# A change to a kernel

A Trainium2 kernel in Tile for eight cores. Each change is traced through the code before it is run; then its result is given, and at the end why.

## The inputs

From the reference program:

~~~python
D_MODEL = 2048
BATCH = 1
SEQ = 256
DEPTH = 1
CTX_LEN = 256
GRID_W = 64
MLA_HEADS = 8
MLA_Q_RANK = 512
MLA_KV_RANK = 512
MLA_NOPE = 128
MLA_ROPE = 64
MLA_V = 128
MLA_QK = MLA_NOPE + MLA_ROPE
ROPE_BASE = 10000.0
Q_BLOCK = 128
DN_HEADS = 8
DN_DK = 128
DN_DV = 128
DN_CONV = 3
DN_CHUNK = 64
FFN_HIDDEN = 5504
FFN_CONV = 3
EPS = 1e-6
IN_SPLITS = (MLA_Q_RANK, MLA_KV_RANK, MLA_ROPE,
             DN_HEADS * DN_DK, DN_HEADS * DN_DK, DN_HEADS * DN_DV, DN_HEADS * DN_DV,
             2 * DN_HEADS, 2 * DN_HEADS, D_MODEL, D_MODEL)
IN_WIDTH = sum(IN_SPLITS)
kernel_name = 'hybrid_mla_gdn_convglu_dit'
_drawn_inputs = setup_float32
def setup_float32(seed: int = 0) -> dict:
    key = jax.random.key(0)
    ks = jax.random.split(key, 32)
    L, D, H = DEPTH, D_MODEL, DN_HEADS
    f32 = jnp.float32
    def nrm(i, shape, scale):
        return jax.random.normal(ks[i], shape, f32) * scale
    def gain(i, n):
        return 1.0 + 0.01 * jax.random.normal(ks[i], (L, n), f32)
    dt = jnp.exp(jax.random.uniform(ks[20], (L, 2, H), f32, math.log(1e-3), math.log(1e-1)))
    dt_bias = dt + jnp.log(-jnp.expm1(-dt))
    a_log = jnp.log(jax.random.uniform(ks[21], (L, 2, H), f32, 1.0, 16.0))
    return {
        'x': nrm(0, (BATCH, SEQ, D), 1.0),
        'c': nrm(1, (BATCH, D), 1.0),
        'ctx': nrm(2, (BATCH, CTX_LEN, D), 1.0),
        'c_ctx': nrm(3, (D,), 1.0),
        'w_ada': nrm(4, (L, D, 6 * D), 0.5 * D ** -0.5),
        'b_ada': nrm(5, (L, 6 * D), 0.01),
        'norm_mix': gain(6, D),
        'w_in': nrm(7, (L, D, IN_WIDTH), D ** -0.5),
        'q_a_norm': gain(8, MLA_Q_RANK),
        'w_q_b': nrm(9, (L, MLA_Q_RANK, MLA_HEADS * MLA_QK), MLA_Q_RANK ** -0.5),
        'kv_a_norm': gain(10, MLA_KV_RANK),
        'w_kv_b': nrm(11, (L, MLA_KV_RANK, MLA_HEADS * (MLA_NOPE + MLA_V)), MLA_KV_RANK ** -0.5),
        'q_norm': gain(12, MLA_QK),
        'k_norm': gain(13, MLA_QK),
        'w_o_mla': nrm(14, (L, MLA_HEADS * MLA_V, D), (MLA_HEADS * MLA_V) ** -0.5),
        'dn_conv': nrm(15, (L, DN_CONV, DN_HEADS * (2 * DN_DK + DN_DV)), DN_CONV ** -0.5),
        'dn_a_log': a_log,
        'dn_dt_bias': dt_bias,
        'dn_o_norm': gain(16, DN_DV),
        'w_o_dn': nrm(17, (L, DN_HEADS * DN_DV, D), (DN_HEADS * DN_DV) ** -0.5),
        'w_out': nrm(18, (L, D, D), D ** -0.5),
        'norm_ffn': gain(19, D),
        'w_ffn_up': nrm(22, (L, D, 2 * FFN_HIDDEN), D ** -0.5),
        'ffn_conv': nrm(23, (L, FFN_CONV, FFN_HIDDEN), FFN_CONV ** -0.5),
        'w_ffn_down': nrm(24, (L, FFN_HIDDEN, D), FFN_HIDDEN ** -0.5),
    }
def setup_float32(seed=0):
    import zlib
    import numpy as np
    out = dict(_drawn_inputs(seed))
    spreads = {}
    factors = {'ctx': 3.594,
     'b_ada': 5.844,
     'norm_mix': 8.0,
     'q_a_norm': 29.332,
     'w_q_b': 4.249,
     'kv_a_norm': 30.094,
     'q_norm': 24.539,
     'k_norm': 28.008,
     'dn_a_log': 2.811,
     'dn_o_norm': 33.951,
     'norm_ffn': 37.729}
    for name, (base, spread) in spreads.items():
        noise = np.random.default_rng([zlib.crc32(name.encode()), seed]).standard_normal(out[name].shape)
        drawn = base * np.exp(spread * noise) if base else spread * noise
        out[name] = jnp.asarray(drawn.astype(out[name].dtype))
    for name, factor in factors.items():
        out[name] = (out[name] * factor).astype(out[name].dtype)
    return out
def setup_inputs():
    return {k: jnp.asarray(v).astype(jnp.bfloat16) for k, v in setup_float32(0).items()}
~~~

## The kernel

This version passes the check below. Parts that the changes do not touch are left out, as marked.

~~~python
import numpy as np
from contextlib import ExitStack
from concourse import mybir, bass
F32 = mybir.dt.float32
F16 = mybir.dt.float16
BF = mybir.dt.bfloat16
I32 = mybir.dt.int32
AF = mybir.ActivationFunctionType
OP = mybir.AluOpType
AX = mybir.AxisListType
GROUP = [list(range(8))]
# ... lines 12 to 23 stand in the diff
def input_shard_spec():
    return {}
def _masks():
    p = np.arange(128)[:, None]
    f = np.arange(128)[None, :]
    q, g = p % 64, np.arange(64)[None, :]
    same = (p // 64) == (f // 64)
    m = {}
    m["ident"] = p == f
# ... lines 33 to 50 left out
def _rope():
    out = np.zeros((128, 2, 2, 64), np.float32)
    inv = 10000.0 ** (-np.arange(16, dtype=np.float32) / 16)
    for t in range(2):
        tok = t * 128 + np.arange(128)
        for half, pos in ((0, tok // 64), (1, tok % 64)):
            ang = pos[:, None].astype(np.float32) * inv[None, :]
# ... lines 58 to 63 left out
def kernel(tc, ins, outs):
    with ExitStack() as es:
        es.enter_context(tc.manual_schedule(engines={mybir.EngineType.SP}))
        _body(tc, ins, outs, es)
def _body(tc, ins, outs, es):
    nc = tc.nc
    V, A, P, G = nc.vector, nc.scalar, nc.tensor, nc.gpsimd
    big = es.enter_context(tc.sbuf_pool(name="big", bufs=1))
    pp = es.enter_context(tc.psum_pool(name="ps", bufs=8))
    def ps(shape, dt=F32):
        t = pp.tile([128, 512], F32, name="ps", tag="ps")
        n = int(np.prod(shape[1:]))
        if dt == F32:
            v = t[:, 0:n]
        else:
            v = t[:].bitcast(dt)[:, 0:n]
        if len(shape) == 3:
            v = v.rearrange("p (a b) -> p a b", a=shape[1])
        elif len(shape) == 4:
            v = v.rearrange("p (a b c) -> p a b c", a=shape[1], b=shape[2])
        return v
# ... lines 85 to 87 left out
    free = [(0, ARENA)]
    live = []
# ... lines 90 to 99 left out
    def alloc(n, end):
        n = (n + 31) // 32 * 32
        small = n <= KB or end >= 90
        for i in (range(len(free) - 1, -1, -1) if small else range(len(free))):
            o, m = free[i]
            if m >= n:
# ... lines 106 to 112 left out
                live.append((end, off, n))
                return off
        raise RuntimeError(f"arena full at stage {stage[0]} for {n}: free {free}, live {sorted(live, key=lambda x: -x[2])[:40]}")
    def enter(n):
        stage[0] = n
        for e in [x for x in live if x[0] < n]:
            live.remove(e)
            release(e[1], e[2])
        for k in [k for k in rot if rot[k][2] < n]:
            del rot[k]
    def T(shape, dt, name=None, tag=None, bufs=1, end=None):
        cnt[0] += 1
        n = int(np.prod(shape[1:])) * (4 if dt in (F32, I32) else 2)
        if end is None:
            end = stage[0] if name is None else ENDS.get(name, 99)
        assert end >= stage[0], (name, end, stage[0])
        if tag is not None:
            if tag not in rot:
                rot[tag] = [[alloc(n, end) for _ in range(bufs)], 0, end]
            offs, i, _ = rot[tag]
            rot[tag][1] = i + 1
            off = offs[i % len(offs)]
        else:
            off = alloc(n, end)
        return big.tile(shape, dt, name=name or f"t{cnt[0]}", offset=off)
    def ag(out, in_, pattern="R p f -> S p R f"):
        with tc.collective(replica_groups=GROUP, shared_outs=[out], sems=1) as cc:
            (r,) = cc.sems
            inc = cc.remote_dma_broadcast_einops(out, in_, remote_sem=r, repeat=pattern)
            cc.wait_inc(r, inc, acquire=[out])
    A.preload_act_table_set("exp_and_others")
    pid = nc.sync.partition_id()
# ... lines 145 to 149 left out
    ddec = nc.inline_tensor(_decay_masks(), name="cdec")
    drope = nc.inline_tensor(_rope(), name="crope")
    crow = T([32, 128], BF, "crow")
    A.dma_start(out=crow[0:16, :], in_=ins["c_ctx"].rearrange("(k p) -> k p", p=128))
    A.dma_start(out=crow[16:32, :], in_=ins["c"][0].rearrange("(k p) -> k p", p=128))
    ncm = sum(mk[n].shape[1] for n in names)
    cm = T([128, ncm], F16, "cm")
    A.dma_start(out=cm[:, 0:128], in_=dmask[:, 0:128])
# ... lines 158 to 161 left out
    vr = T([32, 128], BF, "vr")
    V.memset(vr[:], 0.0)
    A.dma_start(out=vr[0:2, :], in_=ins["norm_mix"][0].rearrange("(k p) -> k p", p=128)[bass.ds(pida * 2, 2), :])
    bada = ins["b_ada"][0].rearrange("(s k p) -> s k p", s=6, p=128)
    for t in range(2):
        A.dma_start(out=vr[2 + 6 * t:8 + 6 * t, :], in_=bada[:, bass.ds(pida * 2 + t, 1), :].rearrange("s k p -> (s k) p"))
    A.dma_start(out=vr[14:16, :], in_=ins["norm_ffn"][0].rearrange("(k p) -> k p", p=128)[bass.ds(pida * 2, 2), :])
    vb = T([128, 544], BF, "vb")
    A.dma_start(out=vb[:, 512:528], in_=ins["dn_a_log"][0].rearrange("d h -> (d h)").partition_broadcast(128))
    A.dma_start(out=vb[:, 528:544], in_=ins["dn_dt_bias"][0].rearrange("d h -> (d h)").partition_broadcast(128))
    vr2 = T([32, 128], BF, "vr2")
    vr3 = T([32, 128], BF, "vr3")
    G.memset(vr3[:], 0.0)
# ... lines 175 to 181 stand in the diff
    xsrc = [ins["ctx"][0][0:128, :], ins["ctx"][0][128:256, :], ins["x"][0][0:128, :], ins["x"][0][128:256, :]]
    for t in range(4):
        SP.dma_start(out=xin[t][:], in_=xsrc[t])
    for kh in range(2):
        for s in range(2):
            SP.dma_start(out=wada1[:, kh * 8:kh * 8 + 8, s, :], in_=wav[:, kh * 8:kh * 8 + 8, s, bass.ds(pid * 256, 256)])
    SP.dma_start(out=cm[:, 128:], in_=dmask[:, 128:])
    idH = M["ident"]
    idF_ = T([128, 128], F32, "idF_")
# ... lines 191 to 193 left out
    for n in ("negLmF", "negLmB", "blk", "sel0", "sel1", "LcF", "LcB"):
        t_ = T([128, M[n].shape[1]], F32, n if n in ENDS else "f" + n)
        G.tensor_copy(t_[:], M[n])
        MF[n] = t_[:]
    idB = T([128, 128], BF, "idB")
    V.tensor_copy(idB[:], idH)
    mh = T([128, 16], F32, "mh")
    G.memset(mh[:], -0.5)
    ones = T([128, 128], F32, "ones")
    G.memset(ones[:], 1.0)
    onesb = T([128, 1], BF, "onesb")
    G.memset(onesb[:], 1.0)
    def rsq(out, in_):
        n = in_.shape[-1]
        G.tensor_tensor(out=out, in0=in_, in1=mh[:, 0:n], op=OP.pow)
    ct32 = T([32, 128], F32, "ct32")
    A.activation(ct32[:], crow[:], AF.Tanh, scale=0.5)
    V.tensor_scalar(out=ct32[:], in0=ct32[:], scalar1=0.5, scalar2=0.5, op0=OP.mult, op1=OP.add)
    csil = T([32, 128], F16, "csil")
    V.tensor_tensor(out=csil[:], in0=ct32[:], in1=crow[:], op=OP.mult)
    pct = ps([128, 32], F16)
    P.transpose(pct, csil[:], M["ident"][0:32, 0:32])
    cT = T([128, 32], F16, "cT")
    V.tensor_copy(cT[:], pct)
    pvt = ps([128, 32], BF)
    P.transpose(pvt, vr[:], idB[0:32, 0:32])
    vT = T([128, 32], F32, "vT")
    V.tensor_copy(vT[:], pvt)
    b1 = T([128, 2], F32, "b1")
    V.tensor_scalar(out=b1[:], in0=vT[:, 3:15:6], scalar1=1.0, scalar2=None, op0=OP.add)
    sst = T([128, 4], F32, "sst")
# ... lines 225 to 232 stand in the diff
        V.tensor_scalar(out=sst[:, t:t + 1], in0=sst[:, t:t + 1], scalar1=1.0 / 2048, scalar2=EPS, op0=OP.mult, op1=OP.add)
        rsq(rx[:, t:t + 1], sst[:, t:t + 1])
        V.tensor_scalar(out=xh[:], in0=xin[t][:], scalar1=rx[:, t:t + 1], scalar2=None, op0=OP.mult)
        for b in range(2):
            pt = ps([128, 8, 128], F16)
            for k in range(8):
                P.transpose(pt[:, k, :], xh[:, (b * 8 + k) * 128:(b * 8 + k + 1) * 128], idH)
            dst = xT[:, b * 8:b * 8 + 8, t * 128:(t + 1) * 128]
            if b == 0:
                V.tensor_copy(dst, pt)
            else:
                A.copy(dst, pt)
    enter(1)
    pads = [[ps([128, 2]) for t in range(2)] for s in range(2)]
    cTv = cT[:].rearrange("p (w k) -> p w k", w=2)
    for kh in range(2):
        for s in range(2):
            for t in range(2):
                for k in range(kh * 8, kh * 8 + 8):
                    P.matmul(pads[s][t], lhsT=wada1[:, k, s, t * 128:(t + 1) * 128], rhs=cTv[:, :, k], start=(k == 0), stop=(k == 15))
    pay1 = T([128, 2, 2, 2], F32, "pay1")
    for t in range(2):
        V.tensor_scalar(out=pay1[:, 0, t, :], in0=pads[1][t], scalar1=b1[:, t:t + 1], scalar2=vT[:, t:t + 1], op0=OP.add, op1=OP.mult)
        V.tensor_scalar(out=pay1[:, 1, t, :], in0=pads[0][t], scalar1=vT[:, 2 + 6 * t:3 + 6 * t], scalar2=None, op0=OP.add)
    ev1 = T([128, 8, 8], F32, "ev1")
    win = ins["w_in"][0].rearrange("(k p) n -> p k n", p=128)
    wdk = T([128, 16, 128], BF, "wdk")
    wtk = T([128, 16, 96], BF, "wtk")
    wlt = T([128, 16, 128], BF, "wlt")
    wdv = T([128, 16, 128], BF, "wdv")
    wdq = T([128, 16, 128], BF, "wdq")
    wz = T([128, 16, 128], BF, "wz")
    wga = T([128, 16, 2, 256], BF, "wga")
    G.tensor_copy(wdk[0:1, :, 0:1], pay1[0:1, 0, 0, 0:1].unsqueeze(1).to_broadcast([1, 16, 1]))
    def ld_win(w_, c0, n, src):
        for kq in range(4):
            SP.dma_start(out=w_[:, kq * 4:kq * 4 + 4, c0:c0 + n], in_=win[:, kq * 4:kq * 4 + 4, bass.ds(src, n)])
    oQ, oK, oV, oZ = 1088, 2112, 3136, 4160
    oDA, oGA, oGB = 5184, 5216, 7264
    ld_win(wdk, 0, 128, pid * 128 + oK)
    SP.dma_start(out=vr2[0:4, :], in_=ins["q_a_norm"][0].rearrange("(k p) -> k p", p=128))
    SP.dma_start(out=vr2[4:8, :], in_=ins["kv_a_norm"][0].rearrange("(k p) -> k p", p=128))
    SP.dma_start(out=vr2[8:17, :], in_=ins["dn_conv"][0].rearrange("t (j r p) -> (t j) r p", j=3, p=128)[:, bass.ds(pid, 1), :].rearrange("a r p -> (a r) p"))
    ld_win(wtk, 64, 32, oDA)
    ld_win(wtk, 0, 64, 1024)
    ld_win(wlt, 0, 128, pid * 128)
    cdec = T([128, 4, 64], BF, "cdec")
    SP.dma_start(out=cdec[:], in_=ddec[:, :].rearrange("p (a b) -> p a b", a=4))
    ld_win(wdv, 0, 128, pid * 128 + oV)
    ld_win(wdq, 0, 128, pid * 128 + oQ)
    wq = T([128, 4, 192], BF, "wq")
    wkv = T([128, 4, 256], BF, "wkv")
    SP.dma_start(out=wkv[:], in_=ins["w_kv_b"][0].rearrange("(r p) n -> p r n", p=128)[:, :, bass.ds(pid * 256, 256)])
    SP.dma_start(out=wq[:], in_=ins["w_q_b"][0].rearrange("(r p) n -> p r n", p=128)[:, :, bass.ds(pid * 192, 192)])
    rope = T([128, 2, 2, 64], F32, "rope")
    SP.dma_start(out=rope[:], in_=drope[:, :].rearrange("p (t a b) -> p t a b", t=2, a=2))
    SP.dma_start(out=vb[:, 0:192], in_=ins["q_norm"][0].partition_broadcast(128))
    SP.dma_start(out=vb[:, 192:384], in_=ins["k_norm"][0].partition_broadcast(128))
    SP.dma_start(out=vb[:, 384:512], in_=ins["dn_o_norm"][0].partition_broadcast(128))
    ld_win(wz, 0, 128, pid * 128 + oZ)
    for i in range(2):
        for kq in range(4):
            SP.dma_start(out=wga[:, kq * 4:kq * 4 + 4, i, :], in_=win[:, kq * 4:kq * 4 + 4, bass.ds(pid * 256 + (oGA, oGB)[i], 256)])
    xs = T([128, 2, 256], BF, "xs")
    SP.dma_start(out=xs[:], in_=ins["x"][0].rearrange("(t p) n -> p t n", p=128)[:, :, bass.ds(pid * 256, 256)])
    for j in range(6):
        n = 128 if j < 5 else 48
        SP.dma_start(out=vr3[3 * j:3 + 3 * j, 0:n], in_=ins["ffn_conv"][0][:, bass.ds(pid * 688 + j * 128, n)])
    wom = T([128, 8, 256], BF, "wom")
# ... lines 302 to 315 stand in the diff
                A.activation(o, i, AF.Identity, scale=s1, bias=s2)
            elif q == 6:
# ... lines 318 to 330 stand in the diff
    V.tensor_scalar(out=vF[:, 8:17], in0=pv2[:, 8:17], scalar1=0.5, scalar2=None, op0=OP.mult)
    V.tensor_copy(vF[:, 0:8], pv2[:, 0:8])
    lsc = T([128, 1], F32, "lsc")
    V.tensor_copy(lsc[:], vF[:, bass.ds(pidv, 1)])
    padk = T([128, 2, 258], F16, "padk")
    padv = T([128, 2, 258], F16, "padv")
    padq = T([128, 1, 258], F16, "padq")
    for t_ in (padk, padv, padq):
        V.memset(t_[:, :, 0:1], 0.0)
        V.memset(t_[:, :, 257:258], 0.0)
    cdg = T([128, 9, 128], F16, "cdg")
    for q in (1, 2, 0):
        for j in range(3):
            G.tensor_scalar(out=cdg[:, 3 * q + j, :], in0=idH, scalar1=vF[:, 8 + 3 * j + q:9 + 3 * j + q], scalar2=None, op0=OP.mult)
    def conv_silu(padt, n, q, out):
# ... lines 346 to 359 stand in the diff
                yield
    def bc(ap, shape):
        return ap.unsqueeze(2).to_broadcast(shape)
    kt = T([128, 512], F16, "kt")
    vt = T([128, 512], F16, "vt")
    qt = T([128, 256], F16, "qt")
    krf = T([128, 4, 64], F32, "krf")
    dadb = T([128, 4, 32], F32, "dadb")
    zt = T([128, 2, 128], F32, "zt")
    evl = T([128, 8, 512], F16, "evl")
    evs = T([128, 8, 4], F32, "evs")
    bS = T([128, 2, 4], F32, "bS")
# ... lines 372 to 382 left out
    VK = T([128, 2, 4, 2, 128], F16, "VK")
    KE = T([128, 2, 4, 128], F16, "KE")
    ide = T([128, 2, 4, 2, 128], F16, "ide")
    nrm = T([128, 8], F32, "nrm")
    rn = T([128, 8], F32, "rn")
    eg = T([128, 8], F32, "eg")
    beg = T([128, 8], F32, "beg")
    een = T([128, 8], F32, "een")
    ech = T([128, 2, 8], F32, "ech")
    def lat_done(p):
        latp = T([128, 512], F16, "latp")
        A.activation(latp[:], p, AF.Copy, scale=lsc[:, 0:1])
        lsq = T([128, 512], BF, "lsq")
        A.activation(lsq[:], p, AF.Square)
        lat_done.t = (latp, lsq)
    def lat_send():
        latp, lsq = lat_done.t
        p = ps([128, 4])
        for t in range(4):
            P.matmul(p[:, t:t + 1], lhsT=lsq[:, t * 128:(t + 1) * 128], rhs=onesb[:], start=True, stop=True)
        lss = T([128, 4], F32, "lss")
        V.tensor_copy(lss[:], p)
        with tc.collective(replica_groups=GROUP, shared_outs=[evl[:], evs[:]], sems=1) as cc:
            (r,) = cc.sems
            inc = cc.remote_dma_broadcast_einops(evl[:], latp[:], remote_sem=r, repeat="R p f -> S p R f")
            inc += cc.remote_dma_broadcast_einops(evs[:], lss[:], remote_sem=r, repeat="R p f -> S p R f")
            cc.wait_inc(r, inc, acquire=[evl[:], evs[:]])
        yield
    def z_done(p, t):
        A.copy(zt[:, t, :], p)
# ... lines 413 to 419 stand in the diff
    def gates():
        for i in range(2):
# ... lines 422 to 428 stand in the diff
                            V.tensor_scalar(out=tg[:, i], in0=tg[:, i], scalar1=0.5, scalar2=0.5, op0=OP.mult, op1=OP.add)
                        yield
    mod = T([128, 3, 2], F32, "mod")
    g2b = T([128, 256], F32, "g2b")
    wa2 = {}
    def ada2(s_, i):
        w = wa2[s_]
        if s_ < 5:
            p = ps([128, 2])
            for ct in range(2):
                for k in range(16):
                    P.matmul(p[:, ct:ct + 1], lhsT=w[:, k, ct * 128:(ct + 1) * 128], rhs=cT[:, 16 + k:17 + k], start=(k == 0), stop=(k == 15))
                if ct == 0:
                    yield
            V.tensor_tensor(out=mod[:, i, :], in0=p, in1=vT[:, 2 + s_:14 + s_:6], op=OP.add)
            if s_ == 4:
                V.scalar_tensor_tensor(out=mod[:, 2, :], in0=mod[:, 2, :], scalar=1.0, in1=vT[:, 14:16], op0=OP.add, op1=OP.mult)
        else:
            p = ps([128, 256])
            for k in range(16):
                P.matmul(p, lhsT=cT[:, 16 + k:17 + k].to_broadcast([128, 128]), rhs=w[:, k, :], start=(k == 0), stop=(k == 15))
                if k == 7:
                    yield
            V.tensor_tensor(out=g2b[:], in0=p, in1=bg2[:], op=OP.add)
        yield
    def chain(*gs):
        for g in gs:
            yield from g
    def mat(tag="nm", bufs=14):
        return T([128, 4, 64], F16, tag=tag, bufs=bufs, end=4)[:]
    def mm8(l, r):
        p = ps(B4)
        for t in range(4):
            for h in H:
                P.matmul(p[h, t, :], lhsT=l[h, t, :], rhs=r[h, t, :], start=True, stop=True)
        return p
    def tr8(x):
        p = ps(B4, F16)
        for t in range(4):
            for h in H:
                P.transpose(p[h, t, :], x[h, t, :], M["id64"][h, :])
        return p
    def evac(p, e, add=None):
        o = mat()
        if add is not None:
            V.tensor_tensor(out=o, in0=p, in1=add, op=OP.add)
        elif e == 0:
            A.copy(o, p)
# ... lines 477 to 479 left out
    st = [dict(), dict()]
    def sq_norm(src, n, c0):
# ... lines 482 to 485 left out
    def dn_k():
        conv_silu(padk, 2, 1, kt[:].rearrange("p (a b) -> p a b", a=2))
        ksq = T([128, 512], BF, "ksq")
        A.activation(ksq[:], kt[:], AF.Square)
        yield
        p = ps([128, 4, 128], F16)
        for t in range(4):
            P.transpose(p[:, t, :], kt[:, t * 128:(t + 1) * 128], idH)
        pn = sq_norm(ksq, 4, 0)
        V.tensor_scalar(out=nrm[:, 0:4], in0=pn, scalar1=EPS, scalar2=None, op0=OP.add)
        rsq(rn[:, 0:4], nrm[:, 0:4])
        V.tensor_tensor(out=Kt[:], in0=p, in1=bc(rn[:, 0:4], [128, 4, 128]), op=OP.mult)
# ... lines 498 to 501 left out
        A.copy(KT[:], p)
        yield
    def dn_gate():
        dsel = T([128, 4, 4], F32, "dsel")
        V.tensor_copy(dsel[:].rearrange("p x t -> p t x").unsqueeze(3), dadb[:].rearrange("p t (x h) -> p t x h", h=8)[:, :, :, bass.ds(pidv, 1)])
        dta = T([128, 2, 4], F32, "dta")
        V.tensor_tensor(out=dta[:], in0=dsel[:, 0:2, :], in1=asel[:, 2:4].unsqueeze(2).to_broadcast([128, 2, 4]), op=OP.add)
        dn_ = T([128, 2, 4], F32, "dn_")
        V.scalar_tensor_tensor(out=dn_[:], in0=dta[:], scalar=-1.0, in1=dta[:], op0=OP.mult, op1=OP.min)
        A.activation(dn_[:], dn_[:], AF.Exp)
        A.activation(dn_[:], dn_[:], AF.Ln, bias=1.0)
        V.scalar_tensor_tensor(out=gS[:], in0=dta[:], scalar=0.0, in1=dn_[:], op0=OP.max, op1=OP.add)
        V.scalar_tensor_tensor(out=gS[:], in0=gS[:], scalar=-1.0, in1=nea[:].unsqueeze(2).to_broadcast([128, 2, 4]), op0=OP.mult, op1=OP.mult)
        ab = T([128, 2, 4], F32, "ab")
        V.scalar_tensor_tensor(out=ab[:], in0=dsel[:, 2:4, :], scalar=-1.0, in1=dsel[:, 2:4, :], op0=OP.mult, op1=OP.min)
        A.activation(ab[:], ab[:], AF.Exp)
        num = T([128, 2, 4], F32, "num")
        V.tensor_scalar(out=num[:], in0=dsel[:, 2:4, :], scalar1=0.0, scalar2=None, op0=OP.is_ge)
        V.tensor_tensor(out=bS[:], in0=ab[:], in1=num[:], op=OP.max)
        V.tensor_scalar(out=ab[:], in0=ab[:], scalar1=1.0, scalar2=None, op0=OP.add)
        V.reciprocal(ab[:], ab[:])
        V.tensor_tensor(out=bS[:], in0=bS[:], in1=ab[:], op=OP.mult)
        V.tensor_scalar(out=nb[:], in0=bS[:], scalar1=-1.0, scalar2=None, op0=OP.mult)
        yield
    def decay(d, lat):
        n = 2 if lat else 4
        p = ps([128, n, 64])
        g = gS[:, d, 4 - n:4]
        P.matmul(p, lhsT=idB[:], rhs=cdec[:, (2 if lat else 0) + d, :].unsqueeze(1).to_broadcast([128, n, 64]), start=True, stop=False)
# ... lines 531 to 534 left out
        P.matmul(p, lhsT=MF["negLmF" if d == 0 else "negLmB"], rhs=bc(g, [128, n, 64]), start=False, stop=True)
# ... lines 536 to 563 left out
        V.tensor_tensor(out=een[:], in0=gc[:, 1, :], in1=gc[:, 0, :], op=OP.add)
        A.activation(een[:], een[:], AF.Exp)
        V.tensor_tensor(out=beg[:], in0=eg[:], in1=nb[:].rearrange("p d t -> p (d t)"), op=OP.mult)
# ... lines 567 to 615 left out
    def dn_vq():
# ... lines 617 to 619 left out
        qsq = T([128, 256], BF, "qsq")
# ... lines 621 to 633 left out
        V.tensor_scalar(out=nrm[:, 4:6], in0=pn, scalar1=128.0, scalar2=128.0 * EPS, op0=OP.mult, op1=OP.add)
# ... lines 635 to 637 left out
        V.tensor_tensor(out=Qt[:], in0=pq, in1=bc(rn[:, 4:6], [128, 2, 128]), op=OP.mult)
# ... lines 639 to 659 left out
    def dn_scan():
# ... lines 661 to 675 left out
        for th in range(2):
# ... lines 677 to 703 left out
        S = [None, None]
        for i in range(7):
            for d in range(2):
# ... lines 707 to 713 left out
                s_ = T([128, 128], F16, tag=f"S{d}", bufs=7, end=4)
# ... lines 715 to 737 left out
        V.tensor_scalar(out=oss[:], in0=oss[:], scalar1=1.0 / 128, scalar2=EPS, op0=OP.mult, op1=OP.add)
# ... lines 739 to 748 left out
    def z_gate():
        thz = T([128, 2, 128], F32, "thz")
        A.activation(thz[:], zt[:], AF.Tanh, scale=0.5)
        V.scalar_tensor_tensor(out=zt[:], in0=thz[:], scalar=1.0, in1=zt[:], op0=OP.add, op1=OP.mult)
        V.scalar_tensor_tensor(out=zt[:], in0=zt[:], scalar=0.5, in1=vb[:, 384:512].unsqueeze(1).to_broadcast([128, 2, 128]), op0=OP.mult, op1=OP.mult)
        yield
    def mla():
        lsum = T([128, 2, 4], F32, "lsum")
        V.tensor_reduce(out=lsum[:], in_=evs[:].rearrange("p (x r) t -> p x t r", x=2), axis=AX.X, op=OP.add)
        V.tensor_scalar(out=lsum[:], in0=lsum[:], scalar1=1.0 / 512, scalar2=EPS, op0=OP.mult, op1=OP.add)
# ... lines 759 to 767 left out
        for t in range(4):
            p = ps([128, 256])
            for r in range(4):
                P.matmul(p, lhsT=evl[:, 4 + r, t * 128:(t + 1) * 128], rhs=wkv[:, r, :], start=(r == 0), stop=(r == 3))
            A.activation(mjk[:, 0:64], krf[:, t, :], AF.Square, accum_out=sk[:, t:t + 1])
            A.activation(mjk[:, 0:128], p[:, 0:128], AF.Square, accum_out=su[:, t:t + 1])
            V.tensor_copy(kvs[:, t, :], p)
            if t >= 2:
                p = ps([128, 192])
                for r in range(4):
                    P.matmul(p, lhsT=evl[:, r, t * 128:(t + 1) * 128], rhs=wq[:, r, :], start=(r == 0), stop=(r == 3))
                A.activation(mjk[:], p, AF.Square, accum_out=sq_[:, t - 2:t - 1])
# ... lines 780 to 784 left out
        V.tensor_tensor(out=arg[:, 0:4], in0=arg[:, 0:4], in1=su[:], op=OP.mult)
        V.tensor_tensor(out=arg[:, 0:4], in0=arg[:, 0:4], in1=sk[:], op=OP.add)
        V.tensor_tensor(out=arg[:, 4:6], in0=arg[:, 4:6], in1=sq_[:], op=OP.add)
        V.tensor_scalar(out=arg[:, 0:4], in0=arg[:, 0:4], scalar1=1.0 / 192, scalar2=EPS, op0=OP.mult, op1=OP.add)
        V.tensor_scalar(out=arg[:, 4:6], in0=arg[:, 4:6], scalar1=1.0 / 192, scalar2=None, op0=OP.mult)
# ... lines 790 to 792 left out
        for t in range(4):
            A.activation(vv[:, t, :], kvs[:, t, 128:256], AF.Copy, scale=skv[:, t:t + 1])
        yield
        skr = T([128, 4], F32, "skr")
        V.tensor_tensor(out=skr[:], in0=skv[:], in1=rr[:, 0:4], op=OP.mult)
# ... lines 798 to 801 left out
        def do_rope(dst, src):
            m1 = T([128, 2, 64], F32, tag="rp1", bufs=2, end=4)
            m2 = T([128, 2, 64], F32, tag="rp2", bufs=2, end=4)
            V.tensor_tensor(out=m1[:], in0=src, in1=rope[:, :, 0, :], op=OP.mult)
            for a in range(2):
                V.tensor_tensor(out=m2[:].rearrange("p t (h a f) -> p t h a f", h=2, a=2)[:, :, :, a, :],
                                in0=src.rearrange("p t (h a f) -> p t h a f", h=2, a=2)[:, :, :, 1 - a, :],
                                in1=rope[:, :, 1, :].rearrange("p t (h a f) -> p t h a f", h=2, a=2)[:, :, :, a, :], op=OP.mult)
            V.tensor_tensor(out=dst, in0=m1[:], in1=m2[:], op=OP.add)
        for t in range(2, 4):
            V.scalar_tensor_tensor(out=kr_[:, t - 2, :], in0=krf[:, t, :], scalar=rr[:, t:t + 1], in1=vb[:, 320:384], op0=OP.mult, op1=OP.mult)
            V.scalar_tensor_tensor(out=qr_[:, t - 2, :], in0=qs[:, t - 2, 128:192], scalar=rr[:, 2 + t:3 + t], in1=vb[:, 128:192], op0=OP.mult, op1=OP.mult)
        yield
        for t in range(4):
            V.scalar_tensor_tensor(out=kn[:, t, 0:128], in0=kvs[:, t, 0:128], scalar=skr[:, t:t + 1], in1=vb[:, 192:320], op0=OP.mult, op1=OP.mult)
        for t in range(2):
            V.scalar_tensor_tensor(out=kn[:, t, 128:192], in0=krf[:, t, :], scalar=rr[:, t:t + 1], in1=vb[:, 320:384], op0=OP.mult, op1=OP.mult)
# ... lines 819 to 821 left out
        for t in range(2):
            V.scalar_tensor_tensor(out=qn[:, t, 0:128], in0=qs[:, t, 0:128], scalar=rr[:, 4 + t:5 + t], in1=vb[:, 0:128], op0=OP.mult, op1=OP.mult)
# ... lines 824 to 830 left out
        A.copy(kTn[:], p.rearrange("p a b -> p (a b)"))
# ... lines 832 to 840 left out
        A.copy(qTn[:], p[:, 0].rearrange("p a b -> p (a b)"))
        V.tensor_copy(qTr[:], p[0:64, 1].rearrange("p a b -> p (a b)"))
        yield
        SC = 192.0 ** -0.5
        PT = T([128, 4, 2, 128], BF, "PT")
        prs, sms = [], []
        for t in range(2):
            p = ps([128, 512])
            P.matmul(p, lhsT=qTn[:, t * 128:(t + 1) * 128], rhs=kTn[:], start=True, stop=False)
            P.matmul(p, lhsT=qTr[:, t * 128:(t + 1) * 128], rhs=kTr[:], start=False, stop=True)
# ... lines 851 to 857 stand in the diff
            sms.append(sm)
            yield
        for t in range(2):
            V.reciprocal(sms[t][:], sms[t][:])
            prb = T([128, 512], BF, tag="prb", bufs=2, end=4)
            V.tensor_scalar(out=prb[:], in0=prs[t][:], scalar1=sms[t][:], scalar2=None, op0=OP.mult)
            pt = ps([128, 4, 128], BF)
            for j in range(4):
                P.transpose(pt[:, j, :], prb[:, j * 128:(j + 1) * 128], idB[:])
            if t == 0:
                V.tensor_copy(PT[:, :, t, :], pt)
            else:
                A.copy(PT[:, :, t, :], pt)
# ... lines 871 to 874 left out
        A.copy(ymT[:], pym)
        ag(evm[:], ymT[:])
        yield
    mm0 = T([128, 2, 256], F32, "mm0")
    evm = T([128, 8, 256], BF, "evm")
    evd = T([128, 8, 256], BF, "evd")
    ymT = T([128, 256], BF, "ymT")
    ydT = T([128, 256], BF, "ydT")
    def merge_mla():
        for ct in range(2):
            pm = ps([128, 256])
            for r in range(8):
                P.matmul(pm, lhsT=wom[:, r, ct * 128:(ct + 1) * 128], rhs=evm[:, r, :], start=(r == 0), stop=(r == 7))
            V.tensor_tensor(out=mm0[:, ct, :], in0=tg[:, 0, ct, :], in1=pm, op=OP.mult)
            yield
    def run(g, n=99):
        for _ in range(n):
            if next(g, 0) == 0:
                return
    def k_done(p):
        A.copy(padk[:, :, 1:257], p.rearrange("p (a b) -> p a b", a=2))
    def v_done(p):
        A.copy(padv[:, :, 1:257], p.rearrange("p (a b) -> p a b", a=2))
    def q_done(p):
        A.copy(padq[:, :, 1:257], p.rearrange("p (a b) -> p a b", a=1))
    def tok_done(t):
        def f(p):
# ... lines 902 to 908 stand in the diff
    A.activation(nea[:], asel[:, 0:2], AF.Exp)
    K = dn_k()
    run(tokp(wtk, 96, 0, tok_done(0)))
    run(K, 1)
    run(tokp(wtk, 96, 1, tok_done(1)))
    run(K, 1)
    run(tokp(wtk, 96, 2, tok_done(2)))
    run(tokp(wtk, 96, 3, tok_done(3)))
# ... lines 917 to 928 stand in the diff
    run(lat_send())
    run(sysm, 1)
    run(dv, 1)
    run(dn_cum())
    run(inv, 1)
    run(dv, 1)
    run(inv, 1)
    run(dv, 1)
    run(inv, 1)
    run(dv, 1)
    run(inv, 1)
    A.preload_act_table_set("exp_and_others")
    run(vq, 1)
# ... lines 942 to 1011 stand in the diff
    for ct in range(2):
        pm = ps([128, 256])
        for r in range(8):
            P.matmul(pm, lhsT=wod[:, r, ct * 128:(ct + 1) * 128], rhs=evd[:, r, :], start=(r == 0), stop=(r == 7))
        m1 = T([128, 256], F32, tag="mg", bufs=2)
        V.tensor_tensor(out=m1[:], in0=tg[:, 1, ct, :], in1=pm, op=OP.mult)
        mrg = T([128, 256], BF, f"mrg{ct}")
        V.tensor_tensor(out=mrg[:], in0=m1[:], in1=mm0[:, ct, :], op=OP.add)
# ... lines 1020 to 1025 stand in the diff
        for t in range(2):
            P.transpose(pxs[:, ct, t, :], xs[:, t, ct * 128:(ct + 1) * 128], idB[:])
    xsT = T([128, 2, 256], F32, "xsT")
    V.tensor_copy(xsT[:], pxs.rearrange("p a t b -> p a (t b)"))
    x1T = T([128, 2, 256], F32, "x1T")
    pay6 = [T([128, 262], BF, f"pay6{ct}") for ct in range(2)]
    sq6 = T([128, 2, 256], BF, "sq6")
    ev6 = []
    pw = [ps([128, 256]) for _ in range(2)]
    for b in range(2):
        for ct in range(2):
            for r in range(8):
                P.matmul(pw[ct], lhsT=wot[:, r * 2 + b, ct * 128:(ct + 1) * 128], rhs=ev5[b][:, r, :], start=(b == 0 and r == 0), stop=(b == 1 and r == 7))
    ps6 = ps([128, 2, 2])
    for ct in range(2):
        V.scalar_tensor_tensor(out=x1T[:, ct, :], in0=pw[ct], scalar=mod[:, 0, ct:ct + 1], in1=xsT[:, ct, :], op0=OP.mult, op1=OP.add)
        A.activation(sq6[:, ct, :], x1T[:, ct, :], AF.Square)
        V.tensor_scalar(out=pay6[ct][:, 0:256], in0=x1T[:, ct, :], scalar1=mod[:, 2, ct:ct + 1], scalar2=None, op0=OP.mult)
        V.tensor_copy(pay6[ct][:, 256:257], mod[:, 1, ct:ct + 1])
        V.tensor_copy(pay6[ct][:, 257:258], mod[:, 1, ct:ct + 1])
        for t in range(2):
            P.matmul(ps6[:, ct, t:t + 1], lhsT=sq6[:, ct, t * 128:(t + 1) * 128], rhs=onesb[:], start=True, stop=True)
        V.tensor_copy(pay6[ct][:, 258:260], ps6[:, ct, :])
        V.tensor_tensor(out=pay6[ct][:, 260:262], in0=ps6[:, ct, :], in1=pay6[ct][:, 258:260], op=OP.subtract)
        e = T([128, 8, 262], BF, f"ev6{ct}")
        ag(e[:], pay6[ct][:])
        ev6.append(e)
    px1 = ps([128, 2, 2, 128])
    for t in range(2):
        for ct in range(2):
            P.transpose(px1[:, t, ct, :], x1T[:, ct, t * 128:(t + 1) * 128], idF)
    x1t = T([128, 2, 256], F32, "x1t")
    V.tensor_copy(x1t[:], px1.rearrange("p t c b -> p t (c b)"))
    ss2 = T([128, 2], F32, "ss2")
    ss4 = T([128, 2, 4], F32, "ss4")
    for ct in range(2):
        V.tensor_reduce(out=ss4[:, ct, :], in_=ev6[ct][:, :, 258:262].rearrange("p r c -> p c r"), axis=AX.X, op=OP.add)
    V.tensor_reduce(out=ss2[:], in_=ss4[:].rearrange("p c (h t) -> p t c h", h=2), axis=AX.XY, op=OP.add)
    V.tensor_scalar(out=ss2[:], in0=ss2[:], scalar1=1.0 / 2048, scalar2=EPS, op0=OP.mult, op1=OP.add)
# ... lines 1065 to 1069 left out
        V.tensor_scalar(out=r2b[:, t, :], in0=ones[:], scalar1=r2[:, t:t + 1], scalar2=None, op0=OP.mult)
# ... lines 1071 to 1073 left out
    wdv_ = ins["w_ffn_down"][0].rearrange("(r q) n -> q r n", r=8)
    G.tensor_copy(wdn[0:1, :, :, 0:1], ev6[0][0:1, 0, 0:48].rearrange("p (j r) -> p j r", j=6).unsqueeze(3))
    for j in range(6):
        n = 128 if j < 5 else 48
        for rh in range(2):
            SP.dma_start(out=wdn[0:n, j, rh * 4:rh * 4 + 4], in_=wdv_[j * 128:j * 128 + n, rh * 4:rh * 4 + 4, bass.ds(pid * 256, 256)])
    acts = []
    for j in range(6):
        n = 128 if j < 5 else 48
        pgv = [ps([128, 257]) for _ in range(2)]
        steps = [(b, s_) for b in range(2) for s_ in range(2)] if j == 0 else [(b, s_) for s_ in range(2) for b in range(2)]
        for b, s_ in steps:
            for r in range(8):
                P.matmul(pgv[s_][0:n], lhsT=wup[:, r * 2 + b, s_ * 688 + j * 128:s_ * 688 + j * 128 + n], rhs=ev6[b][:, r, 0:257],
                         start=(b == 0 and r == 0), stop=(b == 1 and r == 7))
        pg_, pv_ = pgv
        bb = T([128, 2], F32, tag="bb", bufs=3)
        V.tensor_copy(bb[0:n, 0:1], pg_[0:n, 256:257])
        V.tensor_copy(bb[0:n, 1:2], pv_[0:n, 256:257])
        gp = T([128, 258], F32, tag="gp", bufs=2)
        G.memset(gp[:, 0:1], 0.0)
        G.memset(gp[:, 257:258], 0.0)
        gtmp = T([128, 256], F32, tag="gtmp", bufs=2)
        V.tensor_tensor(out=gtmp[0:n], in0=pg_[0:n, 0:256], in1=rbc[0:n], op=OP.mult)
        A.activation(gp[0:n, 1:257], gtmp[0:n], AF.Identity, bias=bb[0:n, 0:1])
        u = T([128, 256], F32, tag="fu", bufs=2)
        wc = 3 * j
        V.tensor_scalar(out=u[0:n], in0=gp[0:n, 0:256], scalar1=vG[0:n, wc:wc + 1], scalar2=None, op0=OP.mult)
        for q in (1, 2):
            V.scalar_tensor_tensor(out=u[0:n], in0=gp[0:n, q:q + 256], scalar=vG[0:n, wc + q:wc + q + 1], in1=u[0:n], op0=OP.mult, op1=OP.add)
        th = T([128, 256], F32, tag="fth", bufs=2)
        A.activation(th[0:n], u[0:n], AF.Tanh)
        V.scalar_tensor_tensor(out=u[0:n], in0=th[0:n], scalar=1.0, in1=u[0:n], op0=OP.add, op1=OP.mult)
        vl = T([128, 256], F32, tag="fvl", bufs=2)
        V.tensor_tensor(out=vl[0:n], in0=pv_[0:n, 0:256], in1=rbc[0:n], op=OP.mult)
        act = T([128, 256], BF, tag="act", bufs=2)
        V.scalar_tensor_tensor(out=act[0:n], in0=vl[0:n], scalar=bb[0:n, 1:2], in1=u[0:n], op0=OP.add, op1=OP.mult)
        e7 = T([128, 8, 256], BF, f"e7_{j}")
# ... lines 1112 to 1129 stand in the diff
~~~

## The check

Each version is built for the chip and then run in the instruction-level simulator with its race detector on. The run must end, and the outputs must be finite and agree with the reference within bounds. A version can fail by a data race, a semaphore race, a deadlock, NaN or inf, wrong values, a read of memory that it has not written, or a refusal by the build. The simulator fills memory that was never written with NaN and refuses most reads of bytes that still belong to an earlier tile. Tile gives a tile its slot at its first write; tiles of one tag take their slots in the order in which the code first writes them, while other ready work may be reordered; a deadlock over slots is found when the kernel is built.

## Change 1, to the kernel above

~~~diff
--- before.py
+++ after.py
@@ -12,12 +12,14 @@
 EPS = 1e-6
 KB = 1024
 ENDS = dict(crow=0, vr=0, vr2=2, vr3=6, wada1=1, wdk=2, wdv=2, wtk=2, wlt=2, wdq=2, wz=2, wga=3, wq=4, wkv=4, rope=4, vb=4, xs=8, wom=5, wod=7,
-            wot=8, ct32=0, csil=0, cT=6, xT=1, sst=0, rx=0, pay1=1, ev1=1, hT=3, padk=2, padv=2, padq=2, wup=9, wdn=10, cdec=3,
+            wot=8, ct32=0, csil=0, cT=6, xT=1, sst=0, rx=0, pay1=1, ev1=1, hTc=2, hTl=3, padk=2, padv=2, padq=2, wup=9, wdn=10, cdec=3,
             mrg0=7, mrg1=7, ev50=8, ev51=8, xsT=8, x1T=9, pay60=9, pay61=9, sq6=8, ev60=9, ev61=9, r2b=9, rbc=9,
             bg2=6, tg=7, mm0=7, evd=7)
 for _n in ("kt qt vt dadb krf zt latp lsq lss evl evs D DT ksq qsq Kt KT Vt Qt QT AT VK KE UW ATr QM thz ojk ydt mjk kvs qs kn qn vv kTn kTr "
            "qTn qTr PT ymT ydT ide Qe kr_ qr_ cdg negLmF negLmB fblk fsel0 fsel1 LcF LcB evm").split():
     ENDS[_n] = 4
+for _n in "latp lsq ksq kt vt qt qsq cdg lss".split():
+    ENDS[_n] = 2
 for _t in range(4):
     ENDS[f"xin{_t}"] = 0
     ENDS[f"xh{_t}"] = 0
@@ -175,7 +177,7 @@
     G.memset(vr2[:], 0.0)
     SP = nc.sync
     xin = [T([128, 2048], BF, f"xin{t}") for t in range(4)]
-    xhs = [T([128, 2048], F16, f"xh{t}") for t in range(2)]
+    xhs = [T([128, 2048], F16, f"xh{t}") for t in range(4)]
     xT = T([128, 16, 512], F16, "xT")
     wada1 = T([128, 16, 2, 256], BF, "wada1")
     wav = ins["w_ada"][0].rearrange("(k p) (s c) -> p k s c", p=128, s=6)
@@ -225,8 +227,8 @@
     rx = T([128, 4], F32, "rx")
     junk = T([128, 2048], BF)
     for t in range(4):
-        xh = xhs[t % 2]
-        if t % 2 == 0:
+        xh = xhs[t]
+        if t != 1:
             A.activation(junk[:], xin[t][:], AF.Square, accum_out=sst[:, t:t + 1])
         else:
             V.scalar_tensor_tensor(out=xh[:], in0=xin[t][:], scalar=1.0, in1=xin[t][:], op0=OP.mult, op1=OP.mult, accum_out=sst[:, t:t + 1])
@@ -302,14 +304,21 @@
     wod = T([128, 8, 256], BF, "wod")
     SP.dma_start(out=wom[:], in_=ins["w_o_mla"][0].rearrange("(r p) n -> p r n", p=128)[:, :, bass.ds(pid * 256, 256)])
     SP.dma_start(out=wod[:], in_=ins["w_o_dn"][0].rearrange("(r p) n -> p r n", p=128)[:, :, bass.ds(pid * 256, 256)])
-    wot = T([128, 16, 256], BF, "wot")
-    SP.dma_start(out=wot[:], in_=ins["w_out"][0].rearrange("(k p) n -> p k n", p=128)[:, :, bass.ds(pid * 256, 256)])
     ag(ev1[:], pay1[:].rearrange("p a b c -> p (a b c)"))
     ev1v = ev1[:].rearrange("p r (a t w) -> p r a t w", a=2, t=2)
-    hT = T([128, 16, 512], F16, "hT")
+    enter(2)
+    wup = T([128, 16, 1376], BF, "wup")
+    ET = mybir.EngineType
+    region = ExitStack()
+    region.enter_context(tc.manual_schedule(engines={ET.PE, ET.Activation, ET.DVE, ET.Pool}))
+    B4 = [128, 4, 64]
+    H = (slice(0, 64), slice(64, 128))
+    hTc = T([128, 16, 256], F16, "hTc")
+    hTl = T([128, 16, 256], F16, "hTl")
+    hh = (hTc, hTl)
     for k in range(16):
         for w in range(2):
-            o, i = hT[:, k, w * 256:w * 256 + 256], xT[:, k, w * 256:w * 256 + 256]
+            o, i = hh[w][:, k, :], xT[:, k, w * 256:w * 256 + 256]
             s1, s2 = ev1v[:, k // 2, 0, k % 2, w:w + 1], ev1v[:, k // 2, 1, k % 2, w:w + 1]
             q = (2 * k + w) % 8
             if q in (1, 4):
@@ -318,13 +327,8 @@
                 G.tensor_scalar(out=o, in0=i, scalar1=s1, scalar2=s2, op0=OP.mult, op1=OP.add)
             else:
                 V.tensor_scalar(out=o, in0=i, scalar1=s1, scalar2=s2, op0=OP.mult, op1=OP.add)
-    enter(2)
-    wup = T([128, 16, 1376], BF, "wup")
-    ET = mybir.EngineType
-    region = ExitStack()
-    region.enter_context(tc.manual_schedule(engines={ET.PE, ET.Activation, ET.DVE, ET.Pool}))
-    B4 = [128, 4, 64]
-    H = (slice(0, 64), slice(64, 128))
+    def hs(k, t):
+        return hh[t // 2][:, k, (t % 2) * 128:(t % 2) * 128 + 128]
     pv2 = ps([128, 32], BF)
     P.transpose(pv2, vr2[:], idB[0:32, 0:32])
     vF = T([128, 32], F32, "vF")
@@ -346,14 +350,18 @@
         p = ps([128, n, 256])
         for j in range(3):
             P.matmul(p, lhsT=cdg[:, 3 * q + j, :], rhs=padt[:, :, j:j + 256], start=(j == 0), stop=(j == 2))
-        th = T([128, 2, 256], F16, tag="cth", bufs=2, end=4)
+        th = T([128, 2, 256], F16, tag="cth", bufs=2, end=2)
         th = th[:, 0:n, :]
         A.activation(th, p, AF.Tanh)
         V.scalar_tensor_tensor(out=out, in0=th, scalar=1.0, in1=p, op0=OP.add, op1=OP.mult)
-    def proj(w, n0, n1, kstep, done):
-        p = ps([128, n1 - n0])
+    def proj(w, full, kstep, done):
+        p = ps([128, 512 if full else 256])
         for k in range(16):
-            P.matmul(p, lhsT=w[:, k, :], rhs=hT[:, k, n0:n1], start=(k == 0), stop=(k == 15))
+            if full:
+                P.matmul(p[:, 0:256], lhsT=w[:, k, :], rhs=hTc[:, k, :], start=(k == 0), stop=(k == 15), skip_group_check=True)
+                P.matmul(p[:, 256:512], lhsT=w[:, k, :], rhs=hTl[:, k, :], start=False, stop=(k == 15), skip_group_check=True)
+            else:
+                P.matmul(p, lhsT=w[:, k, :], rhs=hTl[:, k, :], start=(k == 0), stop=(k == 15))
             if k % kstep == kstep - 1:
                 if k == 15:
                     done(p)
@@ -413,7 +421,7 @@
     def tokp(w, n, t, done):
         p = ps([128, n])
         for k in range(16):
-            P.matmul(p, lhsT=hT[:, k, t * 128:(t + 1) * 128], rhs=w[:, k, 0:n], start=(k == 0), stop=(k == 15))
+            P.matmul(p, lhsT=hs(k, t), rhs=w[:, k, 0:n], start=(k == 0), stop=(k == 15))
         done(p)
         yield
     tg = T([128, 2, 2, 256], F16, "tg")
@@ -422,7 +430,7 @@
             p = ps([128, 2, 256])
             for ct in range(2):
                 for k in range(16):
-                    P.matmul(p[:, ct, :], lhsT=wga[:, k, i, ct * 128:(ct + 1) * 128], rhs=hT[:, k, 256:512], start=(k == 0), stop=(k == 15))
+                    P.matmul(p[:, ct, :], lhsT=wga[:, k, i, ct * 128:(ct + 1) * 128], rhs=hTl[:, k, :], start=(k == 0), stop=(k == 15))
                     if k % 8 == 7:
                         if k == 15 and ct == 1:
                             A.activation(tg[:, i], p, AF.Tanh, scale=0.5)
@@ -851,7 +859,7 @@
             mx = T([128, 1], F32, tag="mx", bufs=2, end=4)
             V.reduce_max(out=mx[:], in_=p, axis=AX.X)
             V.tensor_scalar(out=mx[:], in0=mx[:], scalar1=-SC, scalar2=None, op0=OP.mult)
-            pr_ = T([128, 512], F32, tag="pr_", bufs=2, end=4)
+            pr_ = T([128, 512], F16, tag="pr_", bufs=2, end=4)
             sm = T([128, 1], F32, tag="sm", bufs=2, end=4)
             A.activation(pr_[:], p, AF.Exp, scale=SC, bias=mx[:], accum_out=sm[:])
             prs.append(pr_)
@@ -902,7 +910,7 @@
             A.copy(dadb[:, t, :], p[:, 64:96])
             A.copy(krf[:, t, :], p[:, 0:64])
         return f
-    run(proj(wdk, 0, 512, 4, k_done))
+    run(proj(wdk, True, 4, k_done))
     asel = T([128, 4], F32, "asel")
     V.tensor_copy(asel[:].unsqueeze(2), vb[:, 512:544].rearrange("p (x h) -> p x h", h=8)[:, :, bass.ds(pidv, 1)])
     nea = T([128, 2], F32, "nea")
@@ -917,12 +925,20 @@
     run(K, 1)
     A.preload_act_table_set("natural_log_exp_and_others")
     run(dn_gate())
-    lat = proj(wlt, 0, 512, 4, lat_done)
-    dv = proj(wdv, 0, 512, 4, v_done)
-    dq = proj(wdq, 256, 512, 8, q_done)
+    lat = proj(wlt, True, 4, lat_done)
+    dv = proj(wdv, True, 4, v_done)
+    dq = proj(wdq, False, 8, q_done)
     zz = chain(tokp(wz, 128, 2, lambda p: z_done(p, 0)), tokp(wz, 128, 3, lambda p: z_done(p, 1)))
     gt = gates()
     inv, vq, scan, m, mg = dn_inv(), dn_vq(), dn_scan(), mla(), merge_mla()
+    def load_wa2(s_, gate=None):
+        w = T([128, 16, 256], BF, tag="wa2", bufs=2, end=6)
+        if gate is not None:
+            G.tensor_copy(w[0:1, 0, 0:1], gate)
+        for kq in range(4):
+            SP.dma_start(out=w[:, kq * 4:kq * 4 + 4, :], in_=wav[:, kq * 4:kq * 4 + 4, s_, bass.ds(pid * 256, 256)])
+        wa2[s_] = w
+    a2 = chain(ada2(2, 0), ada2(3, 1))
     run(lat, 4)
     sysm = dn_sys()
     run(sysm, 1)
@@ -942,70 +958,61 @@
     run(dq, 1)
     run(inv, 2)
     run(dq, 1)
+    run(m, 1)
+    run(inv, 2)
     run(vq, 1)
-    run(inv, 1)
+    run(m, 1)
+    run(inv, 2)
     run(vq, 1)
-    run(inv, 1)
+    run(m, 1)
+    run(inv, 2)
     run(vq, 1)
-    run(zz)
+    run(m, 1)
+    run(zz, 1)
+    run(inv, 2)
+    run(vq, 1)
+    run(m, 1)
+    run(zz, 1)
     enter(3)
-    G.tensor_copy(wup[0:1, 0, 0:1], evl[0:1, 0, 0:1])
+    load_wa2(2, evl[0:1, 0, 0:1])
+    load_wa2(3)
     wuv = ins["w_ffn_up"][0].rearrange("(k p) (s n) -> p k s n", p=128, s=2)
     for k in range(16):
         for s_ in range(2):
             SP.dma_start(out=wup[:, k:k + 1, s_ * 688:(s_ + 1) * 688], in_=wuv[:, k:k + 1, s_, bass.ds(pid * 688, 688)])
-    run(z_gate())
+    run(inv, 2)
+    run(vq, 1)
+    run(m, 1)
     run(gt, 1)
     run(inv, 2)
+    run(m, 1)
     run(vq, 1)
-    run(gt, 1)
-    run(inv, 2)
-    run(vq, 1)
-    run(gt, 1)
-    run(m, 1)
-    run(inv, 2)
-    run(vq, 1)
-    run(gt, 1)
-    run(m, 1)
-    run(inv, 2)
-    run(gt, 2)
-    run(m, 1)
-    run(inv, 2)
-    run(gt, 2)
-    enter(4)
-    def load_wa2(s_):
-        w = T([128, 16, 256], BF, tag="wa2", bufs=2, end=6)
-        for kq in range(4):
-            SP.dma_start(out=w[:, kq * 4:kq * 4 + 4, :], in_=wav[:, kq * 4:kq * 4 + 4, s_, bass.ds(pid * 256, 256)])
-        wa2[s_] = w
-    load_wa2(2)
-    load_wa2(3)
-    run(m, 1)
     run(scan, 1)
     run(m, 1)
     run(scan, 1)
+    run(gt, 1)
     run(m, 1)
     run(scan, 2)
+    run(a2, 1)
     for i in range(7):
-        run(m, 2 if i in (1, 3) else 1)
+        run(m, 1)
         run(scan, 1)
+        run(gt, 1)
+        run(a2, 1)
     run(m)
     run(scan, 1)
-    enter(5)
-    run(mg)
-    run(ada2(2, 0))
-    run(ada2(3, 1))
-    region.close()
+    run(gt)
+    run(a2)
     load_wa2(4)
     load_wa2(5)
     bg2 = T([128, 256], BF, "bg2")
     SP.dma_start(out=bg2[:], in_=ins["b_ada"][0][bass.ds(pid * 256 + 5 * 2048, 256)].partition_broadcast(128))
-    run(ada2(4, 2))
-    run(ada2(5, 3))
-    pv3 = ps([128, 32], BF)
-    P.transpose(pv3, vr3[:], idB[0:32, 0:32])
-    vG = T([128, 32], F32, "vG")
-    V.tensor_scalar(out=vG[:], in0=pv3, scalar1=0.5, scalar2=None, op0=OP.mult)
+    enter(4)
+    wot = T([128, 16, 256], BF, "wot")
+    SP.dma_start(out=wot[:], in_=ins["w_out"][0].rearrange("(k p) n -> p k n", p=128)[:, :, bass.ds(pid * 256, 256)])
+    enter(5)
+    run(mg)
+    region.close()
     enter(7)
     wdn = T([128, 6, 8, 256], BF, "wdn")
     ev5 = []
@@ -1020,6 +1027,12 @@
         e = T([128, 8, 256], BF, f"ev5{ct}")
         ag(e[:], mrg[:])
         ev5.append(e)
+    run(ada2(4, 2))
+    run(ada2(5, 3))
+    pv3 = ps([128, 32], BF)
+    P.transpose(pv3, vr3[:], idB[0:32, 0:32])
+    vG = T([128, 32], F32, "vG")
+    V.tensor_scalar(out=vG[:], in0=pv3, scalar1=0.5, scalar2=None, op0=OP.mult)
     enter(8)
     pxs = ps([128, 2, 2, 128], BF)
     for ct in range(2):
@@ -1112,18 +1125,19 @@
         ag(e7[0:n], act[0:n])
         acts.append(e7)
     enter(10)
-    for t in range(2):
-        p = ps([128, 256])
+    for t, c0, c1 in ((0, 0, 256), (1, 0, 128), (1, 128, 256)):
+        w_ = c1 - c0
+        p = ps([128, w_])
         first = True
         for j in range(6):
             n = 128 if j < 5 else 48
             for r in range(8):
-                P.matmul(p, lhsT=acts[j][0:n, r, t * 128:(t + 1) * 128], rhs=wdn[0:n, j, r, :], start=first, stop=(j == 5 and r == 7))
+                P.matmul(p, lhsT=acts[j][0:n, r, t * 128:(t + 1) * 128], rhs=wdn[0:n, j, r, c0:c1], start=first, stop=(j == 5 and r == 7))
                 first = False
         fo = T([128, 256], F32, tag="fo", bufs=2)
-        V.tensor_tensor(out=fo[:], in0=p, in1=g2b[:], op=OP.mult)
+        V.tensor_tensor(out=fo[:, 0:w_], in0=p, in1=g2b[:, c0:c1], op=OP.mult)
         fb = T([128, 256], BF, tag="fb", bufs=2)
-        V.tensor_tensor(out=fb[:], in0=fo[:], in1=x1t[:, t, :], op=OP.add)
-        e8 = T([128, 8, 256], BF, f"e8_{t}")
-        ag(e8[:], fb[:])
-        SP.dma_start(out=outs[0][0, t * 128:(t + 1) * 128, :], in_=e8[:].rearrange("p r c -> p (r c)"))
+        V.tensor_tensor(out=fb[:, 0:w_], in0=fo[:, 0:w_], in1=x1t[:, t, c0:c1], op=OP.add)
+        e8 = T([128, 8, w_], BF, f"e8_{t}_{c0}")
+        ag(e8[:], fb[:, 0:w_])
+        SP.dma_start(out=outs[0][0, t * 128:(t + 1) * 128, :].rearrange("p (r c) -> p r c", r=8)[:, :, c0:c1], in_=e8[:])
~~~

### Trace

1. Hunks in order.
- ENDS: `hT=3` becomes `hTc=2, hTl=3`. `latp lsq ksq kt vt qt qsq cdg lss` end at 2.
- `xhs`: four F16 tiles of 4096 B instead of two.
- Statistics loop: `xh = xhs[t]`, and only t=1 uses VectorE.
- `wot` moves to `enter(4)`. `enter(2)`, `wup` and the manual region move ahead of the modulation loop. `hT` becomes `hTc` and `hTl`, [128,16,256] F16, 8192 B each.
- `hs(k, t)` selects the half. The old `enter(2)` block goes.
- `cth` ends at 2. `proj` writes two column halves of one bank.
- `tokp`, `gates`: operands renamed.
- `pr_` becomes F16.
- `proj` calls change, `load_wa2` gains a gate, and `a2` is a chain.
- The schedule is reordered. `wup`'s gate write goes. `ada2(4)`, `ada2(5)` and `vG` move after the `ev5` gathers.
- The final loop has three column pieces, with `e8` per piece.

2. `xhs`. For t=0..3, `xh` is a distinct tile, written by `V.tensor_scalar(out=xh[:], in0=xin[t][:] ...)` before its transposes. For t=1 the square pass writes `xh` first and the scaling then overwrites it. For t=0, 2, 3 ScalarE writes `junk` and `sst`. Every read has its writer.

3. `proj` with `full`. Is the second half's missing start a fault? p is 512 fp32, one whole bank. At k=0 the left matmul has `start=(k == 0)`, which by the Trainium skill's PSUM page clears written bits over the entire bank in the written quadrants. The right half has `start=False`, meets clear bits and overwrites. At k=1..15 both halves have set bits and add. Matmuls run in program order, and no second start clears the first group. The sums are right.

4. `enter(2)` moved. `enter` releases every live entry with `x[0] < n`. `xT=1` and `ev1=1` stand unchanged in ENDS, so both are given back to `free` here. Yet the loop that follows still reads `xT[:, k, w * 256:w * 256 + 256]` and `ev1v`. Do the new tiles land on `xT`?

5. Low-side layout from printed lines. Large tiles walk `free` from index 0; those of at most 1024 B, or with end >= 90, walk from the last block. The printed sizes in order, from 0:
- `vb` 1088 B: 0..1088.
- four `xin`: ..17472. Four `xh`: ..33856.
- `xT` 16384 B: 33856..50240. `wada1` 16384 B: 50240..66624.
- `junk` 4096 B: 66624..70720.

`enter(1)` frees 1088..33856 and 66624 up. Stage 1 then places `wdk` to 5184, `wtk` (3072) to 8256, `wlt` to 12352, `wdv` to 16448, `wdq` to 20544 and `wz` to 24640. `wga` (16384) does not fit in the 9216 left and goes to 66624..83008. `wq` reaches 26176, `wkv` 28224, `wom` 32320. `wod` needs 4096 against 1536 left, so it takes 83008..87104.

6. At `enter(2)`, 33856..66624 becomes free and, with the 1536 B in front, forms 32320..66624: 34304 B. `wup` is 16*1376*2 = 44032 B, does not fit, and goes to 87104. `hTc` (8192) takes 32320..40512 and `hTl` takes 40512..48704. Both overlap `xT` at 33856..50240. The lines that split and merge free blocks are left out. This placement takes large tiles from a block's low end, as the split between ends implies. Without merging, the first block of 8192 B is `xT` itself, so the overlap remains.

7. Could a trailing write pointer make the overlap harmless byte by byte? `hTc` row k is at 32320+512k, behind the read at 33856+1024k. `hTl` row 0 is at 40512, which is `xT` offset 6656 = 6*1024+512: `xT[:, 6, 256:512]`. That is read only in trip k=6, w=1, after trip k=0 has written over it. Even plain byte ordering therefore would not preserve the data.

8. What does Tile make of it? A tile gets its place at its first write, and an earlier holder of the bytes is released only after all its accessors. The first write of `hTc` is trip k=0, w=0: q=0, so `V.tensor_scalar(out=o, in0=i ...)` with o in `hTc` and i in `xT`. It needs `xT` released. `xT`'s release needs this very instruction's read, plus 31 later ones. The next trip, k=0, w=1, q=1, is ScalarE writing `hTl` and likewise reading `xT`. A middle trip k=8, w=0 is q=0 on VectorE; the last, k=15, w=1, is q=7 on VectorE. All read `xT`, so none can precede its release. The manual region is now entered before the loop, holding VectorE, ScalarE, Pool and TensorE to code order, but the cycle exists without it: the writer is an accessor of the tile it waits for. In the old order `hT` was allocated before `enter(2)`, while `xT` was live, and could not overlap.

9. `ev1` (256 B) is also released early. After the loop, small tiles such as `vF` may take its bytes, but their writes depend only on earlier modulation reads. That is an ordinary wait with no cycle.

10. Remaining places. `load_wa2(2, evl...)` has two slots, with `load_wa2(4)` and `(5)` issued after `run(a2)`, so both earlier tiles have all their readers by then. `wup` loses its gate but its bytes at 87104 up were never held low-side by an earlier tile. `hTl` ends at 3 and `run(gt)` is before `enter(4)`. `ada2(4)` and `ada2(5)` read `wa2`, `cT` and `bg2` after `enter(7)`; an `ev5` tile placed there would wait for those reads, which do not depend on `ev5`. `kt`, `vt` and `cdg` ending at 2 while `vq` continues past `enter(3)` turns on left-out lines.

11. The final loop: `c0:c1` covers 0..256 for t=0 and 0..128, 128..256 for t=1. `outs` rearranged to 8 blocks of 256 and sliced `c0:c1` matches `e8` [128,8,w_]. `g2b` and `x1t` slices have width `w_`. Every output column is written once.

12. Weighing. The accumulation, the F16 exponentials and the output split close. The decisive fault is the placement of `hTc` and `hTl` over `xT`, whose reads are the sources of their writes. It is met first, at the start of stage 2, on every schedule. The forecast is a slot cycle found at build. The remaining doubt is the unseen block-splitting code; a different treatment of overlap would surface as wrong values or a refused read.

Verdict before the run: it deadlocks (chance of passing: 12 in 100).

### Result

The version deadlocked.

~~~text
concourse.bass_interp.DeadlockException: Deadlock detected!
Tile hTc_436 (needed by I-444, InstTensorScalarPtr from kernel.py::327) is waiting for a slot of tag 'offset=32320 bytes=8192 bufs=1 align_bytes=32' of pool 'big' (bufs=1); live tiles on the bytes of that tag's free slots: xT_135.
Tile hTl_437 (needed by I-439, InstActivation from kernel.py::325) is waiting for a slot of tag 'offset=40512 bytes=8192 bufs=1 align_bytes=32' of pool 'big' (bufs=1); live tiles on the bytes of that tag's free slots: xT_135.
If tiles on the same bytes must be live at the same time, give one of them other bytes, for example with offset= or a larger ring window.
Core 0, ins I-440, InstTensorScalarPtr from kernel.py::329 deadlocked waiting for instruction I-438, InstTensorScalarPtr from kernel.py::329 to start in instruction I-440
Core 0, ins I-441, InstTensorScalarPtr from kernel.py::329 deadlocked waiting for instruction I-440, InstTensorScalarPtr from kernel.py::329 to start in instruction I-441
Core 0, ins I-442, InstActivation from kernel.py::325 deadlocked waiting for instruction I-439, InstActivation from kernel.py::325 to start in instruction I-442
Core 0, ins I-447, InstActivation from kernel.py::325 deadlocked waiting for instruction I-442, InstActivation from kernel.py::325 to start in instruction I-447
Core 0, ins I-450, InstActivation from kernels/tile_ow
~~~

## Trying a fix

Steps 6 and 8 found it: hTc_436 at 32320 and hTl_437 at 40512 wait for xT_135, their source. Both must be placed before `enter(2)` frees xT. Separately, the change dropped the only printed `run(z_gate())`, leaving `zt` ungated; it returns before the scan.

~~~diff
--- before.py
+++ after.py
@@ -307,6 +307,4 @@
     ag(ev1[:], pay1[:].rearrange("p a b c -> p (a b c)"))
     ev1v = ev1[:].rearrange("p r (a t w) -> p r a t w", a=2, t=2)
-    enter(2)
-    wup = T([128, 16, 1376], BF, "wup")
     ET = mybir.EngineType
     region = ExitStack()
@@ -328,4 +326,6 @@
             else:
                 V.tensor_scalar(out=o, in0=i, scalar1=s1, scalar2=s2, op0=OP.mult, op1=OP.add)
+    enter(2)
+    wup = T([128, 16, 1376], BF, "wup")
     def hs(k, t):
         return hh[t // 2][:, k, (t % 2) * 128:(t % 2) * 128 + 128]
@@ -988,4 +988,5 @@
     run(m, 1)
     run(vq, 1)
+    run(z_gate())
     run(scan, 1)
     run(m, 1)
~~~

Placed while xT is live, the halves take 87104..103488 and wup follows to 147520; xT's 16384 B stay free for stage 2, so the space total equals the failing layout's. The gate runs after both z projections and the last vq step. Remaining risks are fragmentation in the left-out arena, where mla tiles now come earlier, and tiles ending at 2 that left-out lines may still read after `enter(3)`. Chance of passing: 66 in 100.

The patched version passed the check.

The run confirms that the two placements and the gate together pass; no run tested either alone, and the patched version was not run on a chip. The patch cures the slot cycle and adds no order beyond the restored gate. It keeps the split tiles and the early manual region. "Both must be placed before `enter(2)`" is too strong: giving them other bytes than xT's would also do, as the message says. What uses `zt` later stands in left-out lines.

## Why change 1 failed

A tile gets its bytes at its first write and waits for every accessor of the tile that held them; a writer that also reads that tile waits for itself. The check states when the slot is given. Before change 1, `hT` was allocated ahead of `enter(2)`, while `xT` was in `live`, so `alloc` could not hand out its bytes.

The second slip follows another rule: a generator's body runs only when the generator is driven. With `run(z_gate())` gone, nothing printed applies the `Tanh` gate and `vb[:, 384:512]` to `zt`. No run shows that slip by itself.

On a chip. The build stops while the instructions are being ordered, so no program exists and nothing reaches a chip.

The trace in hindsight. The forecast was right. Steps 6 and 8 decided it, with the placement and then a writer that is an accessor of the tile it waits for. The message ties the wait for `hTc` to I-444, from the Pool line 327, where step 8 took the VectorE trip k=0, w=0, the first in code order; the cycle is the same, since both read `xT`. One sentence of step 8 is turned round, "All read `xT`, so none can precede its release": the read of `xT` has to come before that release, and it is the write to `hTc` or `hTl` that cannot. One instruction does both, which closes the cycle. The printed offsets also settle step 6's doubt about the unseen split and merge lines.

That message settled nothing on step 3's shared bank or step 10's late reads, since the build stopped first. The patched version leaves both as change 1 has them, and it passed: the two halves of one bank gave values within bounds, and neither `ada2(4)` and `ada2(5)` after `enter(7)` nor the tiles ending at 2 upset the build or the run.

One slip was missed. Step 1 says only that the schedule is reordered, but change 1 removes `run(z_gate())` and no printed line puts it back. That would likely give wrong values, which no run shows alone, as the use of `zt` is in left-out lines. The patched version calls it after both `run(zz, 1)` and the last `run(vq, 1)`, before the first `run(scan, 1)`.

To carry over. When a stage marker that frees arena bytes moves ahead of a loop, compare the end stage of every tile the loop still reads, and place the loop's newly allocated outputs by bytes: an output on its own input's bytes cannot get its slot. In a reordered call list, also match each removed call with its new place.
